# A change to a kernel

A Trainium2 kernel in Tile. Each change is traced through the code before it is run; then its result is given, and at the end why.

## The inputs

From the reference program:

~~~python
D_MODEL = 1024
BATCH = 1
SEQ = 1024
DEPTH = 1
DEC_BATCH = 8
DEC_SEQ = 8
PAST_LEN = 4096
PAGE_SIZE = 128
HEAD_DIM = 64
ATTN_W = D_MODEL // 2
CONV_W = D_MODEL // 4
POOL_W = D_MODEL - ATTN_W - CONV_W
MIX_W = ATTN_W + CONV_W + POOL_W
N_Q_HEADS = ATTN_W // HEAD_DIM
N_KV_HEADS = 2
Q_PER_KV = N_Q_HEADS // N_KV_HEADS
KV_W = N_KV_HEADS * HEAD_DIM
N_BRANCH = 3
CONV_HEADS = CONV_W // HEAD_DIM
CONV_K = 3
CONV_BUF = CONV_K - 1
POOL_WINDOWS = (2, 4, 8, 16)
POOL_GROUPS = len(POOL_WINDOWS)
POOL_GW = POOL_W // POOL_GROUPS
POOL_BUF = max(POOL_WINDOWS) - 1
CMP_BLOCK = 32
CMP_STRIDE = 16
SLC_BLOCK = 64
N_SLC = 16
WINDOW = 512
SLC_QBLOCK = 64
WIN_QBLOCK = 128
FFN_HIDDEN = -(-(8 * D_MODEL) // (3 * 256)) * 256
IN_WIDTHS = (ATTN_W,) + (KV_W,) * 6 + (N_Q_HEADS * N_BRANCH,) + (CONV_W,) * 3 + (POOL_W,)
IN_W = sum(IN_WIDTHS)
IN_SPLITS = tuple(np.cumsum(IN_WIDTHS)[:-1].tolist())
EPS = 1e-6
NEG = -1e30
FORCE = 1e4
ATTN_SCALE = HEAD_DIM ** -0.5
~~~

The reference program's inputs, by name, type and shape:

~~~text
x_prompt: float32 [1, 1024, 1024]
x_sample: float32 [8, 8, 1024]
cache_nsa_kv: float32 [1, 320, 128, 4, 2, 64]
state_win_kv: float32 [1, 8, 512, 2, 2, 64]
state_conv: float32 [1, 8, 2, 256]
state_pool: float32 [1, 8, 15, 256]
page_table: int32 [8, 32]
c_prompt: float32 [1, 1024]
c_sample: float32 [8, 1024]
norm_mix: float32 [1, 1024]
norm_ffn: float32 [1, 1024]
w_ada: float32 [1, 1024, 6144]
b_ada: float32 [1, 6144]
w_in: float32 [1, 1024, 2328]
w_out: float32 [1, 1024, 1024]
q_norm: float32 [1, 64]
k_norm: float32 [1, 3, 64]
cmp_pe: float32 [1, 2, 32, 64]
cmp_w1: float32 [1, 2, 2048, 64]
cmp_w2: float32 [1, 2, 64, 64]
conv_w: float32 [1, 3, 256]
conv_bias: float32 [1, 256]
pool_w: float32 [1, 4, 64, 64]
pool_scale: float32 [1, 256]
w_up: float32 [1, 1024, 5632]
w_down: float32 [1, 2816, 1024]
~~~

## The kernel

This version passes the check below. Parts that the changes do not touch are left out, as marked.

~~~python
from contextlib import ExitStack
import concourse.bass as bass
import concourse.tile as tile
from concourse import mybir
from concourse._compat import with_exitstack
F32 = mybir.dt.float32
F32R = mybir.dt.float32r
BF16 = mybir.dt.bfloat16
I32 = mybir.dt.int32
AF = mybir.ActivationFunctionType
OP = mybir.AluOpType
AX = mybir.AxisListType
PSUM = bass.MemoryType.PSUM
DRAM = bass.MemoryType.DRAM
P = 128
D = 1024
KT = D // P
SEQ = 1024
# ... lines 19 to 23 left out
HALF = 272
# ... lines 25 to 57 left out
class Kernel:
# ... lines 59 to 72 left out
    def run(self, *tasks):
        for prio, gen in tasks:
            self.spawn(prio, gen)
        while self.tasks:
            now = self.t["pe"]
            task = min((x for x in self.tasks if x[1] + MARGIN <= now), key=lambda x: x[0](), default=None)
            if task is None:
                task = min(self.tasks, key=lambda x: x[1])
                self.t["pe"] = max(now, task[1])
            try:
                task[1] = next(task[2]) or 0.0
            except StopIteration:
                self.tasks.remove(task)
# ... lines 86 to 93 left out
    def take(self, tag):
        f = self.free[tag]
        f.remove(min(f))
        return self.bank(tag)
# ... lines 98 to 129 left out
    def evac(self, out, in_, n, ready=None):
        r = self.t["pe"] if ready is None else ready
        if max(self.t["act"], r) + 0.06 + n * 0.00083 <= max(self.t["dve"], r) + 0.07 + n * 0.00104:
            self.nc.scalar.activation(out, in_, AF.Copy)
# ... lines 134 to 142 left out
    def split(self, hi, lo, src, n, ready=0.0, eng="dve"):
        self.last_hi = self.nc.scalar.activation(hi, src, AF.Copy)
        r = self.use("act", 0.09 + n * 0.00084, ready)
        return self.combine(lo, src, hi.bitcast(F32), OP.subtract, n, r, eng)
    def bank(self, tag="b"):
        return self.ps.tile([P, 512], F32, name="bank", tag=tag, bufs=self.tags[tag])
# ... lines 149 to 157 left out
    def constants(self):
# ... lines 159 to 167 left out
        nc.sync.dma_start(self.pt, i["ptab"])
        self.load = load
        ident = c.tile([P, P], F32, name="ident")
        nc.gpsimd.memset(ident, 0.0)
        nc.gpsimd.affine_select(out=ident, in_=ident, compare_op=OP.not_equal, fill=1.0, base=0,
                                pattern=[[-1, P]], channel_multiplier=1)
        self.ident = ident
        self.mean_d = c.tile([P, P], F32, name="mean_d")
        nc.vector.memset(self.mean_d, 1.0 / D)
        self.mean_h = c.tile([P, P], F32, name="mean_h")
        nc.vector.memset(self.mean_h, 0.0)
        nc.vector.memset(self.mean_h[0:64, 0:64], 1.0 / 64)
        nc.vector.memset(self.mean_h[64:128, 64:128], 1.0 / 64)
        self.eps = c.tile([P, 1], F32, name="eps")
        nc.vector.memset(self.eps, EPS)
        self.kgain = load("kgain", [P, 3])
        self.pe = load("peT", [P, 2, KT, 2])
        self.w2 = load("w2", [P, 64])
    def constants2(self):
        nc, c, load = self.nc, self.c, self.load
        self.bada = load("bada", [P, 6, KT])
        self.norm1 = load("norm1", [P, KT])
# ... lines 190 to 206 stand in the diff
            for k, wd in enumerate((2, 4, 8, 16)):
                h = slice(64 * (k % 2), 64 * (k % 2) + 64)
                nc.vector.tensor_scalar(pm[h, k // 2], pc[h], float(wd), None, op0=OP.min)
            nc.vector.reciprocal(self.pcnt, pm)
    def masks(self, c):
        nc = self.nc
        with self.pool("ctmp") as tp:
            z = tp.tile([P, P], F32, name="z")
            nc.gpsimd.memset(z, 0.0)
            def mask(out, n, pattern, base, cm, op):
                m = tp.tile([P, P], F32, name="m", bufs=3)
                nc.gpsimd.affine_select(out=m[:, :n], in_=z[:, :n], compare_op=op, fill=NEG, base=base,
                                        pattern=pattern, channel_multiplier=cm)
                nc.vector.tensor_copy(out, m[:, :n])
            self.m_slc = c.tile([P, SEQ], BF16, name="m_slc")
            nc.gpsimd.memset(self.m_slc, 0.0)
            mask(self.m_slc[:, SEQ - P:], P, [[-1, P]], 0, 1, OP.is_ge)
            self.m_edge = c.tile([P, 5 * P], BF16, name="m_edge")
            nc.gpsimd.memset(self.m_edge, 0.0)
            mask(self.m_edge[:, :P], P, [[1, P]], 0, -1, OP.is_gt)
            nc.vector.tensor_copy(self.m_edge[:, 4 * P:], self.m_slc[:, SEQ - P:])
            self.m_cmp = c.tile([P, 63], BF16, name="m_cmp")
# ... lines 229 to 234 left out
    def constants3(self, c):
        nc = self.nc
        tp = c
        ti = tp.tile([P, 1], I32, name="ti")
        nc.gpsimd.iota(ti, pattern=[[0, 1]], base=0, channel_multiplier=1)
        t7 = tp.tile([P, 1], I32, name="t7")
        nc.vector.tensor_scalar(t7, ti, 7, None, op0=OP.bitwise_and)
        tv = tp.tile([P, 1], F32, name="tv")
        nc.vector.tensor_copy(tv, t7)
        di = tp.tile([P, P], I32, name="di")
        nc.gpsimd.iota(di, pattern=[[1, P]], base=P, channel_multiplier=-1)
        d7 = tp.tile([P, P], I32, name="d7")
        nc.vector.tensor_scalar(d7, di, 7, None, op0=OP.bitwise_and)
        eq = tp.tile([P, P], F32, name="eq")
# ... lines 249 to 254 left out
        a = tp.tile([P, 4, 64], F32, name="a")
# ... lines 256 to 258 left out
        ge = tp.tile([P, 4, 64], F32, name="ge")
        nc.vector.tensor_scalar(ge, a, 0.0, None, op0=OP.is_ge)
        ok = tp.tile([P, 4, 64], F32, name="ok")
# ... lines 262 to 264 left out
        w = tp.tile([P, 8], F32, name="w")
# ... lines 266 to 270 left out
        si = tp.tile([P, 4, 2, 8, 8], F32, name="si")
# ... lines 272 to 276 left out
        hi = tp.tile([P, 8], F32, name="hi")
        for b2 in range(2):
            nc.gpsimd.iota(hi[64 * b2:64 * b2 + 64], pattern=[[-8, 8]], base=0, channel_multiplier=1,
                           allow_small_or_imprecise_dtypes=True)
        hg = tp.tile([P, 8], F32, name="hg")
        nc.vector.tensor_scalar(hg, hi, 0.0, None, op0=OP.is_ge)
        self.hind = c.tile([P, 8], F32, name="hind")
        nc.vector.scalar_tensor_tensor(self.hind, hi, 7.0, hg, op0=OP.is_le, op1=OP.mult)
    def square_sum(self, pool, ss, x, k, n, ready, width=384, eng="dve"):
        nc = self.nc
        sq = ss if k == 0 else pool.tile([P, width], F32, name="n_t", bufs=3)
        nc.scalar.activation(sq[:, :n], x, AF.Square)
        r = self.use("act", 0.09 + n * 0.00084, ready, table="silu")
        if k:
            r = self.combine(ss[:, :n], ss[:, :n], sq[:, :n], OP.add, n, r, eng)
        return r + 0.1
    def ordered(self, eng, f):
        with self.tc.issue_after(self.order[eng].ins) if eng in self.order else ExitStack():
            self.order[eng] = f()
        return self.order[eng]
    def front(self, h, np_, ap, tp):
        nc, i = self.nc, self.i
        self.order = {}
        A = lambda *a, **k: self.ordered("act", lambda: nc.scalar.activation(*a, **k))
        V = lambda name, *a, **k: self.ordered("dve", lambda: getattr(nc.vector, name)(*a, **k))
        M = lambda *a: self.ordered("pe", lambda: self.mm(*a))
        X = lambda dst, src: self.ordered("sp", lambda: nc.sync.dma_start(dst, src))
        ct = ap.tile([P, KT, 32], F32, name="ct")
        nc.scalar.dma_start(ct, i["cT"])
        self.sc = self.c.tile([P, KT, 32], F32, name="sc")
# ... lines 307 to 313 stand in the diff
        work = lambda: np_.tile([P, 384], F32, name="n_t", bufs=2)
        size = [384, 384, SEQ - CHUNKS[2][0]]
        def x_load(c):
            c0, n = CHUNKS[c]
            X(x[c], i["xT"][:, :, c0:c0 + n])
        def ada_load(y):
            wada[y] = []
            for g in range(4):
                t = ap.tile([P, 2, 256], F32, name="wada", bufs=12)
                X(t, i["wada"][(4 if y < 4 else 0) + g, :, y % 4 * 2:y % 4 * 2 + 2, :])
                wada[y].append(t)
        def token_load(y):
            raw.append(self.stream_tile().rearrange("p a b -> p (a b)")[:, 0:1120].rearrange("p (k m) -> p k m", k=4))
            X(raw[y], i["wtok"][:, y * 4:y * 4 + 4])
        def ada(y, acc):
            for k in range(2):
                for g in range(4):
                    M(acc[32 * g:32 * g + 32, 0:256], self.sc[:, y % 4 * 2 + k, :], wada[y][g][:, k, :],
                      y % 4 + k == 0, y % 4 + k == 4)
            del wada[y]
        def ada_rows(acc):
            t = ap.tile([P, 256], F32, name="ada_s")
            A(t, acc[:, 0:256], AF.Copy)
            return t
        def ada_turn(t, r):
            tr = self.bank()
            for j in range(2):
                self.ordered("pe", lambda: self.tr(tr[:, j * P:(j + 1) * P], t[:, j * P:(j + 1) * P]))
            for j in range(2):
                V("tensor_tensor", self.mod[:, r].rearrange("p (g j) b -> p j g b", j=2)[:, j],
                  tr[:, j * P:(j + 1) * P].rearrange("p (g m) -> p g m", m=32)[:, :, 0:9],
                  self.bada[:, r].rearrange("p (g j) -> p j g", j=2)[:, j][:, :, None].to_broadcast([P, 4, 9]), op=OP.add)
        def square(c, k):
            n = CHUNKS[c][1]
            t = ss if k == 0 else work()[:, :n]
            A(t[:, :n], x[c][:, k, :n], AF.Square)
            if k:
                V("tensor_tensor", ss[:, :n], ss[:, :n], t, op=OP.add)
        def hi(c, k):
            A(h[c][0][:, k, :size[c]], x[c][:, k, :size[c]], AF.Copy)
        def lo(c, k):
            V("tensor_tensor", h[c][1][:, k, :size[c]], x[c][:, k, :size[c]], h[c][0][:, k, :size[c]].bitcast(F32),
              op=OP.subtract)
        def starts(c):
            return 0, P, CHUNKS[c][1] - P
        def sums(c):
            m = self.bank()
            for q, a in enumerate(starts(c)):
                M(m[:, q:q + 1], ss[:, a:a + P], self.mean_d[:, 0:1], True, True)
            A(rt[c], m[:, 0:3], AF.Sqrt, bias=self.eps[:, 0:1])
            V("reciprocal", rt[c], rt[c])
            b = self.pair384(1)
            V("tensor_copy", b.rearrange("p (q m) -> p q m", q=3), rt[c][:, :, None].to_broadcast([P, 3, P]))
            return b
        def spread(c, b):
            n = CHUNKS[c][1]
            m = self.bank()
            for q, a in enumerate(starts(c)):
                z = slice(starts(c)[q - 1] + P - a if q else 0, P)
                M(m[:, a + z.start:a + P], b[z, q * P:q * P + P], self.ident[z, z], True, True)
            rs[c] = self.pair384(2 + c % 2)
            A(rs[c][:, :n], m[:, :n], AF.Copy)
        def scaled(c, k):
            n = size[c]
            V("scalar_tensor_tensor", x[c][:, k, :n], x[c][:, k, :n], s[:, k, 0:1], rs[c][:, :n], op0=OP.mult, op1=OP.mult)
        def hi2(c, k):
            A(h[c][0][:, k, :size[c]], x[c][:, k, :size[c]], AF.Identity, bias=sh[:, k, 0:1])
        def lo2(c, k):
            V("scalar_tensor_tensor", h[c][1][:, k, :size[c]], x[c][:, k, :size[c]], sh[:, k, 0:1],
              h[c][0][:, k, :size[c]].bitcast(F32), op0=OP.add, op1=OP.subtract)
        w = [tp.tile([P, KT, 280], F32R, name="wt_" + z) for z in ("hi", "lo")]
        def token(j, ks=range(KT), acc=None):
            acc = self.bank() if acc is None else acc
            c, a = j // 3, j % 3 * P
            for k in ks:
                for u, v in ((0, 0), (0, 1), (1, 0)):
                    M(acc[:, :280], h[c][u][:, k, a:a + P], w[v][:, k], k == u == v == 0, k == KT - 1 and u == 1)
            return acc
# ... lines 392 to 398 stand in the diff
        x_load(0)
        for y in range(3):
            ada_load(y)
        ss = self.pair384(0)
        for k in range(KT):
            square(0, k)
            hi(0, k)
            lo(0, k)
        acc = self.bank()
        ada(0, acc)
        ada_load(3)
        token_load(0)
        token_load(1)
        x_load(1)
        ada(1, acc)
        x_load(2)
        ada_load(4)
        ada(2, acc)
        b = sums(0)
        ada(3, acc)
        t = ada_rows(acc)
# ... lines 420 to 493 stand in the diff
        for d, a, n in ((self.vt, 0, 256), (self.gates, 256, 24)):
# ... lines 495 to 504 stand in the diff
        self.table = "sigmoid"
    def compress_setup(self, pool):
        nc = self.nc
        self.w1 = self.stream_tile()
        w1 = self.w1.rearrange("p a (b m) -> p (a b) m", m=P)
        self.w1 = w1
        with self.tc.issue_after(self.order["sp"].ins):
            nc.sync.dma_start(w1, self.i["w1"].rearrange("p v k m -> p (v k) m"))
            for x in range(2):
                self.compress_load(x)
        yield self.use("dma", 2.9, self.t["pe"]) + 2.5
        acc = yield from self.bank_of("b")
        with self.tc.issue_after(self.tok_last.ins):
            for kv in range(2):
                for k in range(KT):
                    self.mm(acc[:, 2 * kv:2 * kv + 2], w1[:, kv * KT + k, :], self.pe[:, kv, k, :], k == 0, k == KT - 1)
        pa = pool.tile([P, 4], F32, name="pe_a")
        nc.vector.tensor_copy(pa, acc[:, 0:4])
        self.give("b", self.use("dve", 0.1, self.t["pe"]))
        self.pec = self.c.tile([P, 1], F32, name="pec")
        pv = pool.tile([P, 1], F32, name="pe_v")
# ... lines 526 to 582 left out
    def compress_evac(self, uv, vt, pre, half, n=16):
# ... lines 584 to 586 left out
        for g in range(2):
            vg = vt.rearrange("p g (n c) -> p g n c", c=8)[:, g, dst]
            nc.scalar.activation(vg[0:64], src[64:128, 0, g], AF.Copy)
            nc.scalar.activation(vg[64:128], src[0:64, 1, g], AF.Copy)
# ... lines 591 to 599 left out
        raw = self.stream_tile()
# ... lines 601 to 619 left out
    def compress_post(self, pool, b, vt, pre, r, w=256):
# ... lines 621 to 642 left out
        nc.scalar.activation(ko, o[0][:, 0:w], AF.Copy)
# ... lines 644 to 671 left out
    def weights(self, pool, srcs, bufs=2, raw_bufs=2, lo_eng="dve"):
# ... lines 673 to 681 left out
        def split():
            i = st["s"]
            if i < len(srcs):
# ... lines 685 to 687 left out
                hi = pool.tile([P, D], F32R, name="w_hi", bufs=bufs)
                lo = pool.tile([P, D], F32R, name="w_lo", bufs=bufs)
                r = self.split(hi, lo, t, D, at, lo_eng)
                v = lambda a: a.rearrange("p (k m) -> p k m", m=P)
                st["hl"][i] = (v(hi), v(lo), r)
# ... lines 693 to 700 left out
    def project(self, w, h, ch, n, acc=None, ks=range(KT)):
        acc = self.bank() if acc is None else acc
# ... lines 703 to 706 left out
    def head_norm(self, pool, out, acc, n, gain, tag="b", done=None):
# ... lines 708 to 724 left out
    def conv_steps(self, pool, j):
# ... lines 726 to 732 left out
        r = lambda a, np_, n: a[:, np_:n].rearrange("p (b t) -> p b t", t=NT)
        def cg(ch, acc):
            c0, n = CHUNKS[ch]
            cgs[ch] = pool.tile([P, 384], F32, name="cgs", bufs=3)
            nc.scalar.activation(cgs[ch][:, :n], acc, AF.Copy)
            self.use("act", 0.09 + n * 0.00084, self.t["pe"])
        def ch_(ch, acc):
            c0, n = CHUNKS[ch]
            np_ = min(n, SEQ - c0)
            nc.vector.tensor_tensor(u[:, 2 + c0:2 + c0 + np_], acc[:, :np_], cgs[ch][:, :np_], op=OP.mult)
            y = ys[ch] = pool.tile([P, 384], F32, name="cy", bufs=3)
            parts = [(y[:, :np_], lambda k: u[:, c0 + k:c0 + k + np_])]
            if np_ < n:
                nc.vector.tensor_tensor(us[:, :, 2:], r(acc, np_, n), r(cgs[ch], np_, n), op=OP.mult)
                parts.append((r(y, np_, n), lambda k: us[:, :, k:k + NT]))
# ... lines 748 to 761 left out
    def pooling_steps(self, pool, j):
# ... lines 763 to 774 left out
        def step(ch, acc):
            c0, n = CHUNKS[ch]
            np_ = min(n, SEQ - c0)
            nc.scalar.activation(e[:, 15 + c0:15 + c0 + np_], acc[:, :np_], AF.Copy)
            if np_ < n:
                nc.scalar.activation(es[:, :, 15:], acc[:, np_:n].rearrange("p (b t) -> p b t", t=NT), AF.Copy)
# ... lines 781 to 783 left out
        def finish(r):
# ... lines 785 to 788 left out
            def double(dst, src, sh, rows):
                nc.vector.tensor_tensor(dst[rows, sh:], src[rows, sh:], src[rows, :E - sh], op=OP.add)
                nc.vector.tensor_copy(dst[rows, :sh], src[rows, :sh])
# ... lines 792 to 801 left out
            for g, sg in enumerate((s, s2)):
# ... lines 803 to 805 left out
                nc.vector.tensor_tensor(f[r_], sg[r_, 15:31], self.pcnt[r_, j], op=OP.mult)
                nc.vector.tensor_tensor(f[r_], f[r_], e[r_, 15:31], op=OP.subtract)
                nc.vector.scalar_tensor_tensor(e[r_, 15:], sg[r_, 15:], iw, e[r_, 15:], op0=OP.mult, op1=OP.subtract)
                nc.vector.tensor_copy(e[r_, 15:31], f[r_])
            yield self.use("dve", 4.0) + 0.3
            for c0, n in CHUNKS:
                m = self.bank()
                np_ = min(n, SEQ - c0)
                self.mm(m[:, :np_], pw, e[:, 15 + c0:15 + c0 + np_], True, True)
                if np_ < n:
                    self.mm(m[:, np_:n], pw, es[:, :, 15:], True, True)
                y = pool.tile([P, 384], F32, name="py")
                nc.scalar.activation(y[:, :n], m[:, :n], AF.Copy, scale=self.poolsc[:, j:j + 1])
                self.use("act", 0.22 + n * 0.001, self.t["pe"])
                nc.scalar.dma_start(self.mix_d[:, 6 + j, c0:c0 + n], y[:, :n])
            self.pooled += 1
        return step
    def input_projection(self, h):
        nc = self.nc
        zp_ = self.pool("zout", "left")
        zp = zp_.__enter__()
        self.vt = zp.tile([P, 9, 256], F32, name="vt_")
# ... lines 828 to 838 stand in the diff
        yield from self.hold(lambda: self.ahead)
        hn_, hn, pp_ = self.ahead
        zq_ = self.pool("zq", "left")
        self.q = zq_.__enter__().tile([P, 4, T], F32, name="q")
        self.zout = (zq_, zp_)
        order = ["kc", "vc", "cg0", "ch0", "bg0", "cg1", "ch1", "bg1", "p0", "ks", "p1", "kw", "q0", "q1", "q2", "q3"]
        self.ada2 = self.pool("ada2", "left")
        self.ada_pool = self.ada2.__enter__()
        with self.pool("z", "left") as z:
            load, split, get = self.weights(z, [self.i["win"][ORDER.index(n)] for n in order], raw_bufs=2, bufs=2)
            def tiles(names, step):
                for nm in names:
                    w = get()
                    load()
                    for ch, (c0, n) in enumerate(CHUNKS):
                        yield max(w[2], max(self.h_at[ch]))
                        if nm in PINNED:
                            heads = self.heads
                            acc = self.project(w, h, ch, n, None, range(KT // 2))
                            yield from self.hold(lambda: self.heads > heads)
                            with self.tc.issue_after(self.last_mean.ins):
                                self.project(w, h, ch, n, acc, range(KT // 2, KT))
# ... lines 861 to 866 left out
            def kcv(nm, ch, acc, c0, n):
                self.evac(self.kcv[:, nm == "vc", c0:c0 + n], acc, n)
            def qk(nm, ch, acc, c0, n):
                if nm[0] == "q":
                    out, gain, done = self.q[:, int(nm[1]), c0:c0 + n], self.qgain[:, 0:1], None
                else:
                    j = int(nm == "kw")
                    out, gain = self.ksw[:, j, c0:c0 + n], self.kgain[:, 1 + j:2 + j]
                    done = lambda: nc.gpsimd.dma_start(self.o["kskwT"][:, j, c0:c0 + n], out)
                self.spawn(0, self.head_norm(hn, out, acc, n, gain, done=done))
            load()
            load()
            split()
            self.spawn(0.5, self.late_ada())
            yield from tiles(["kc", "vc"], kcv)
            yield from self.hold(lambda: self.formed == 1)
            pp_.__exit__(None, None, None)
            nc.gpsimd.dma_start(self.o["kcvcT"], self.kcv)
            z0 = self.z_steps
            self.spawn(lambda: 0.9 if self.octets <= PACE * (self.z_steps - z0) else 1.5, self.compress_more())
            with self.pool("conv") as cv:
                for j in range(2):
# ... lines 889 to 894 stand in the diff
                    step = self.pooling_steps(pl, j)
                    yield from tiles(["p" + str(j)], lambda nm, ch, acc, c0, n: step(ch, acc))
                    yield from tiles(names, qk)
                    yield from self.hold(lambda: self.pooled > j)
            with self.pool("pre") as pp:
                self.spawn(0.6, self.more_ahead(pp))
                yield from tiles(["q0", "q1", "q2", "q3"], qk)
                yield from self.hold(lambda: self.formed == 3)
            yield from self.hold(lambda: self.prompt_at and self.heads == 18 and 5 in self.ada_at)
            hn_.__exit__(None, None, None)
        self.ada2.__exit__(None, None, None)
    def first_ahead(self):
        yield from self.hold(lambda: self.front_done)
        hn_, pp_ = self.pool("hn"), self.pool("pre")
        self.ahead = hn_, hn_.__enter__(), pp_
        yield from self.up_weights_ahead(pp_.__enter__(), 0)
    def more_ahead(self, pool):
        for j in range(1, AHEAD_W):
            yield from self.up_weights_ahead(pool, j)
    def up_weights_ahead(self, pool, j):
        nc = self.nc
        raw = pool.tile([P, 2, D], F32, name="p_raw")
# ... lines 917 to 935 left out
    def late_ada(self):
# ... lines 937 to 950 left out
        for i, (r, k) in enumerate(steps):
# ... lines 952 to 962 left out
            for h in range(2):
# ... lines 964 to 971 left out
                for j in range(2):
                    for x in range(2):
                        v = tr[:, j * P + 64 * x:j * P + 64 * x + 64].rearrange("p (q m) -> p q m", m=32)
                        nc.vector.tensor_tensor(mod[:, h, j, x], v[:, :, 0:9],
                                                bada[:, h, j, x][:, :, None].to_broadcast([P, 2, 9]), op=OP.add)
                self.give(tag, self.use("dve", 0.8, self.t["pe"]))
            if r == 4:
                nc.vector.scalar_tensor_tensor(self.s2, self.mod[:, 4], 1.0,
                                               self.norm2[:, :, None].to_broadcast([P, KT, 9]), op0=OP.add, op1=OP.mult)
# ... lines 981 to 990 left out
        self.acc = None
# ... lines 992 to 1002 left out
    def scores(self, pool, u, j, half, br):
# ... lines 1004 to 1009 left out
        if br == "slc":
            kj, off = 0, (0 if j < 7 else 64)
            seg = [(1, 64 - off, ns)] + ([(0, 0, nc_)] if j < 7 else [])
            lo, hi, mask, m0 = off, 64 + ns, self.m_slc, SEQ - ns - 64
        else:
            kj, off = 1, 64 + w0
            seg = [(2, 0, nw)] + ([(0, nw, nc_)] if j == 7 else [])
            lo, hi = 64 + w0, 64 + ns
            mask, m0 = (self.m_edge, -64 - w0) if j >= 4 else (self.m_slc, SEQ - ns - 64)
        cut = [lo, hi] if hi - lo <= 512 else [lo, lo + (hi - lo + 127) // 128 * 64, hi]
# ... lines 1020 to 1030 left out
        Pt = pool.tile([P, 4, SEQ], F32, name="P", bufs=2)
        ready = 0.0
        K = self.K[kj]
        for hl in range(2):
# ... lines 1035 to 1037 left out
            for x, (pieces, parts) in enumerate(banks):
# ... lines 1039 to 1045 left out
                for g in range(2):
                    t[g] = self.t["pe"] + 0.1
                    for (y, col, p0, n, mk) in parts:
                        z = x if y == 0 else 0
                        self.last_evac = nc.vector.tensor_tensor_reduce(out=Pt[:, 2 * g + hl, col:col + n], in0=S[g][:, p0:p0 + n], in1=mk,
                                                       scale=-1.0, scalar=3e38, op0=OP.add, op1=OP.min,
# ... lines 1052 to 1057 left out
            for y, (b, col, n) in enumerate(seg):
                sy = st[:, :, y]
                for g in range(2):
                    Ps = Pt[:, 2 * g + hl, col:col + n]
                    nc.scalar.activation(Ps, Ps, AF.Exp, scale=-1.0, bias=sy[:, g, 0:1], accum_out=sy[:, g, 1:2])
                    ta = self.use("act", 0.14 + n * 0.00042, t[g] + 0.1, table="exp")
                nc.vector.reciprocal(sy[:, :, 2:3], sy[:, :, 1:2])
                if b == 0 and j == 0:
                    nc.vector.tensor_tensor(sy[:, :, 2:3], sy[:, :, 2:3], self.rowok[:, :, None].to_broadcast([P, 2, 1]), op=OP.mult)
                gate = self.gates[:, j].rearrange("p (g c) -> p g c", g=2)[:, :, 3 * r + b:3 * r + b + 1]
# ... lines 1068 to 1078 left out
    def values(self, pool, u, j, half, br, Pt, seg, ready):
# ... lines 1080 to 1094 left out
        A = self.acc
        q = []
        last = tiles[-1][0]
        def pv():
            pt, _, some = q.pop(0)
            self.together([lambda x=x, n=n, v=v, col=col, g=g: self.mm(
                A[64 * g:64 * g + 64, 0:256], v[g], pt[:n, x, 2 * g:2 * g + 2],
# ... lines 1102 to 1133 left out
        if br == "win":
            o = pool.tile([P, 2, P], F32, name="mo", bufs=2)
            nc.scalar.activation(o, A[:, 0:256].rearrange("p (r q) -> p r q", r=2), AF.Copy)
# ... lines 1137 to 1153 left out
    def sample_select(self, pool, p, st):
        nc = self.nc
        part = pool.tile([P, 12, P], F32, name="part", bufs=2)
        nm = pool.tile([P, 12], F32, name="nm", bufs=2)
        den = pool.tile([P, 12], F32, name="den", bufs=2)
        st.update(part=part, nm=nm, den=den)
# ... lines 1160 to 1179 left out
        for j, x in enumerate((8, 10)):
            nc.vector.tensor_tensor_reduce(out=sn[:, j], in0=S2[:, 64 * j:64 * j + 64], in1=self.m_new[:, p],
                                           scale=-1.0, scalar=3e38, op0=OP.add, op1=OP.min, accum_out=nm[:, x:x + 1])
        for j, x in enumerate((8, 10)):
            nc.scalar.activation(sn[:, j], sn[:, j], AF.Exp, scale=-1.0, bias=nm[:, x:x + 1], accum_out=den[:, x:x + 1])
# ... lines 1185 to 1195 left out
        self.mm(g[:, 0:24], self.sel[:, p], self.gates[:, 8], True, True)
# ... lines 1197 to 1201 left out
        nc.vector.tensor_tensor(ga, g[:, 0:24].rearrange("p (h b) -> p b h", b=3),
                                self.hind[:, None, :].to_broadcast([P, 3, 8]), op=OP.mult)
# ... lines 1204 to 1223 left out
        nc.scalar.activation(ct[:, 0:2], tr[:, 0:256].rearrange("p (h c) -> p h c", h=2), AF.Copy)
        nc.scalar.activation(ct[64:128, 2:4], tr[0:64, 256:512].rearrange("p (h c) -> p h c", h=2), AF.Copy)
# ... lines 1226 to 1234 left out
        nc.scalar.activation(part[:, 11], o[:, 0:P], AF.Copy)
# ... lines 1236 to 1241 left out
        nc.vector.tensor_copy(part[:, 8:11:2], o[:, 0:256].rearrange("p (h c) -> p h c", h=2))
# ... lines 1243 to 1267 left out
    def sample_attention(self, pool):
# ... lines 1269 to 1276 left out
        for u in range(36):
# ... lines 1278 to 1292 left out
            if x < 8:
                i1 = st["bias"][:, 8 * x:8 * x + 8][:, :, None].to_broadcast([P, 8, 64])
                nc.vector.tensor_tensor_reduce(out=v(e), in0=v(S[:, 0:512]), in1=i1, scale=-1.0, scalar=3e38,
                                               op0=OP.add, op1=OP.min, accum_out=st["nm"][:, nx:nx + 1])
            else:
                nc.vector.tensor_tensor_reduce(out=e, in0=S[:, 0:512], in1=self.m_win, scale=-1.0, scalar=3e38,
# ... lines 1299 to 1301 left out
            nc.scalar.activation(e, e, AF.Exp, scale=-1.0, bias=st["nm"][:, nx:nx + 1],
# ... lines 1303 to 1306 left out
    def sample_values(self, pool, u, st, kv, e, nx, ready, src):
# ... lines 1308 to 1320 left out
        self.give("a", self.evac(st["part"][:, nx], o[:, 0:P], P))
# ... lines 1322 to 1327 left out
    def sample_combine(self, pool, st, p):
        nc = self.nc
        nm, den, part, gr = st["nm"], st["den"], st["part"], st["gr"]
# ... lines 1331 to 1336 left out
        for x, (a, b) in enumerate(br):
            nc.scalar.activation(w[:, a:b], nm[:, a:b], AF.Exp, scale=-1.0, bias=ds_[:, x:x + 1])
# ... lines 1339 to 1346 left out
        nc.vector.tensor_scalar(o, part[:, 11], gr[:, 0:1], None, op0=OP.mult)
        for c in range(11) if p < 3 else (8, 10, 0, 1, 2, 3, 4, 5, 6, 7, 9):
            nc.vector.scalar_tensor_tensor(o, part[:, c], w[:, c:c + 1], o, op0=OP.mult, op1=OP.add)
# ... lines 1350 to 1397 left out
    def residual(self, out, acc, m, c0, n, gate, x, pool):
        nc = self.nc
        np_ = min(n, SEQ - c0)
        nc.vector.scalar_tensor_tensor(out[:, :np_], acc[:, :np_], gate[:, m, 0:1], x[:, :np_], op0=OP.mult, op1=OP.add)
        if np_ < n:
            r = lambda a: a[:, np_:n].rearrange("p (b t) -> p b t", t=NT)
            tmp = pool.tile([P, NB, NT], F32, name="r_t", bufs=2)
            nc.vector.tensor_tensor(tmp, r(acc), gate[:, m, 1:9][:, :, None].to_broadcast([P, NB, NT]), op=OP.mult)
            nc.vector.tensor_tensor(r(out), r(x), tmp, op=OP.add)
        return self.use("dve", 0.13 + np_ * 0.00104 + (0.27 if np_ < n else 0), self.t["pe"] + 0.1)
# ... lines 1408 to 1417 left out
    def piece(self, pool, src, ready, eng="dve", names=("w_hi", "w_lo"), bufs=9):
        hi = pool.tile([P, 512], F32R, name=names[0], bufs=bufs)
        lo = pool.tile([P, 512], F32R, name=names[1], bufs=bufs)
        v = (lambda a: a) if len(src.shape) == 2 else self.halves
        r = self.split(v(hi), v(lo), src, 512, ready, eng)
        return hi, lo, r
# ... lines 1424 to 1427 left out
    def output_projection(self, wp, pool, nt, x1, opened):
# ... lines 1429 to 1434 left out
        raw, ws, mx, parts = [], [], self.mix0, {}
# ... lines 1436 to 1452 left out
        def mix(n=1):
            for _ in range(n):
                c, k0, t, at = mx.pop(0)
                with self.tc.issue_after(self.w_hi.ins) if c else ExitStack():
                    for k in range(2):
                        hi = pool.tile([P, HALF], F32R, name="mh", bufs=17)
                        lo = pool.tile([P, HALF], F32R, name="ml", bufs=17)
                        r = self.split(hi, lo, t[:, k], HALF, at)
                        parts[c, k0 + k] = (hi, lo, r)
# ... lines 1462 to 1478 left out
        for cs in groups:
            ss = {c: nt.tile([P, HALF], F32, name="n_ss", bufs=2) for c in cs}
            for m in range(KT):
                w = ws.pop(0)
                load()
                for c in cs:
                    yield max(w[0][2], parts[c, 0][2])
                    acc = self.bank()
# ... lines 1487 to 1494 left out
                    if c == 0 and m == 2:
                        with self.tc.issue_after(done.ins):
                            self.sample_store(3, self.bank(), self.co, self.smo)
# ... lines 1498 to 1509 left out
    def late_norm(self, nt, ch, x1, ss, ready):
        nc = self.nc
        c0, n = QUARTERS[ch]
        np_ = min(n, SEQ - c0)
# ... lines 1514 to 1516 left out
        self.mm(m[:, :n], self.mean_d, ss, True, True)
# ... lines 1518 to 1523 left out
        s, sh = self.s2, self.mod[:, 3]
        for x in range(KT):
# ... lines 1526 to 1529 left out
            if np_ < n:
                v = t[:, np_:n].rearrange("p (b t) -> p b t", t=NT)
                nc.vector.tensor_tensor(v, v, s[:, k, 1:9][:, :, None].to_broadcast([P, NB, NT]), op=OP.mult)
                nc.vector.tensor_tensor(v, v, sh[:, k, 1:9][:, :, None].to_broadcast([P, NB, NT]), op=OP.add)
                r = self.use("dve", 0.3)
            nc.scalar.activation(t[:, :np_], t[:, :np_], AF.Identity, scale=s[:, k, 0:1], bias=sh[:, k, 0:1])
# ... lines 1536 to 1539 left out
    def operands(self, pool, nt, p, i, x1, H):
        if p:
            hi, lo = [pool.tile([P, 7, HALF], F32R, name=f"b_{x}{i}") for x in ("hi", "lo")]
            hi, lo = [[a[:, y] for y in range(7)] for a in (hi, lo)]
        else:
            if i == 0:
                self.first = [[pool.tile([P, 4, HALF], F32R, name=f"b_{x}{y}") for x in ("hi", "lo")] for y in range(7)]
            hi, lo = [[self.first[y][x][:, i] for y in range(7)] for x in range(2)]
# ... lines 1548 to 1551 left out
        src = {4: (B21, B11, OP.subtract), 5: (B22,), 2: (B11,), 1: (B11, B22, OP.add), 3: (B12, B22, OP.subtract),
               7: (B21, B22, OP.add), 6: (B11, B12, OP.add)}
        H[p, i] = (hi, lo)
        for y, x in enumerate(PRODUCTS):
# ... lines 1556 to 1559 left out
            self.op_at[p] = self.split(hi[y], lo[y], t, HALF, r)
# ... lines 1561 to 1563 left out
    def up_operands(self, ra, rb):
        A11, A12 = ra[:, 0:512], ra[:, 512:1024]
        A21, A22 = rb[:, 0:512], rb[:, 512:1024]
        return {4: (A22,), 5: (A11, A12, OP.add), 2: (A21, A22, OP.add), 1: (A11, A22, OP.add), 3: (A11,),
                7: (A12, A22, OP.subtract), 6: (A21, A11, OP.subtract)}
# ... lines 1569 to 1589 left out
    def up(self, fp, j, p, W, H, step):
        nc = self.nc
        bank = {}
        g = self.pair(0 if (j, p) == (0, 1) else p + 2 * (j % 2 == 0))
        t1 = lambda name: fp.tile([P, HALF], F32, name=name, bufs=1)
        for y, x in enumerate(PRODUCTS):
            key = {4: "b", 5: "c", 2: "b", 1: "a", 3: "c", 7: "a", 6: "c"}[x]
            first = key not in bank
            yield max(W[y][2], self.op_at[p] if y == 0 else 0.0)
            if first:
                bank[key] = self.bank()
            acc = bank[key][:, :HALF]
# ... lines 1602 to 1605 left out
            b = bank["b"][:, :HALF]
            r = self.t["pe"]
            dve = lambda o, s, z, op: nc.vector.tensor_tensor(o, s, z, op=op)
            if x == 4:
                m4 = t1("f_m")
                nc.scalar.activation(m4, acc, AF.Copy)
                self.use("act", 0.32, r)
            elif x == 5:
                w5 = m4
                dve(w5, m4, acc, OP.subtract)
# ... lines 1616 to 1620 left out
            elif x == 3:
# ... lines 1622 to 1624 left out
                dve(v, v, b, OP.subtract)
# ... lines 1626 to 1641 left out
    def down_operands(self, pool, j, p, g, r):
# ... lines 1643 to 1648 left out
        def form(x, a, b):
            u, v = {5: ("A", 0), 6: ("A", 1), 7: ("C", 0), 4: ("C", 1)}[x]
# ... lines 1651 to 1653 left out
            self.combine(T[x], a, T[b] if isinstance(b, int) else b, OP.subtract, HALF, r, "pool")
# ... lines 1655 to 1667 left out
        self.forming += [lambda f=f, v=v: f(*v) for f, v in (
            (form, (5, B1[:, 1], B1[:, 0])), (form, (7, B2[:, 1], B1[:, 1])), (parts, (B1[:, 0:1], 0)),
            (form, (6, B2[:, 1], 5)), (form, (4, B2[:, 0], 6)), (parts, (B2, 1)), (parts, ("A", 3)), (parts, ("C", 5)))]
# ... lines 1671 to 1685 left out
        raw = {}
# ... lines 1687 to 1732 left out
    def down_plan(self):
# ... lines 1734 to 1736 left out
        raw, temp = {}, {}
# ... lines 1738 to 1748 left out
        def form(x, e):
# ... lines 1750 to 1757 left out
            for z in range(q):
# ... lines 1759 to 1761 left out
                else:
                    w = self.wts.tile([P, 512], F32, name="w_s", bufs=2)
                    at = self.combine(w, t[:, z], X[:, z], OP.subtract if x == 3 else OP.add, 512, r, "pool")
# ... lines 1765 to 1767 left out
                hi, lo = [pool.tile([P, 512], F32R, name=nm, bufs=bufs) for nm in names]
                if x == 7:
                    self.nc.scalar.activation(hi, w, AF.Copy, scale=-1.0)
                    at = self.use("act", 0.52, at)
                    self.nc.vector.scalar_tensor_tensor(lo, w, -1.0, hi.bitcast(F32), op0=OP.mult, op1=OP.subtract)
                    self.use("dve", 0.6, at)
                else:
                    self.split(hi, lo, w, 512, at)
                self.d_w[x, 2 * e + z] = hi, lo
# ... lines 1777 to 1779 left out
        def update(e):
            X = self.d_x[:, 2 * e:2 * e + groups[e][1]]
            t, r = raw["b", e]
            for z in range(groups[e][1]):
                self.combine(X[:, z], t[:, z], X[:, z], OP.subtract, 512, r, "pool")
# ... lines 1785 to 1830 left out
    def x1_back(self, c, h):
        n = min(HALF, SEQ - c * HALF)
        with self.tc.issue_after(self.g_load.ins):
            self.nc.sync.dma_start(self.x2[c][:, 4 * h:4 * h + 4, :n], self.x1_d[:, 4 * h:4 * h + 4, c * HALF:c * HALF + n])
# ... lines 1835 to 1837 left out
    def down_run(self, dp):
        nc = self.nc
        self.dp = dp
        x2 = self.x2 = {}
        self.d_x = dp.tile([P, 11, 512], F32, name="d_x")
        for c in range(4):
            x2[c] = dp.tile([P, KT, HALF], F32, name=f"x2{c}")
        xs = dp.tile([P, KT, NS], F32, name="x2s")
        n3 = SEQ - 3 * HALF
        bank = {}
        s = 0
        self.down_pump(s)
        def done(m, c):
            t = x2[c][:, m]
            if c == 3:
                v = t[:, n3:].rearrange("p (b t) -> p b t", t=NT)
                nc.vector.tensor_tensor(v, v, self.mod[:, 5, m, 1:9][:, :, None].to_broadcast([P, NB, NT]), op=OP.mult)
# ... lines 1855 to 1857 left out
        def out(x, p, i):
            m, c = {2: (i, 0), 1: (i, 0), 6: (i, 1), 7: (4 + i, 1), 4: (4 + i, 0), 5: (4 + i, 1), 3: (i, 1)}[x]
            c += 2 * p
            self.down_gate(x2[c][:, m], bank["xyyyyzz"[(2, 1, 6, 7, 4, 5, 3).index(x)], p][i][:, :HALF], m, c)
            if x in (1, 4, 5, 3):
                done(m, c)
        for f, (x, p) in enumerate(self.d_phases):
            key = "xyyyyzz"[(2, 1, 6, 7, 4, 5, 3).index(x)], p
            new = x in (2, 1, 5)
            if new:
                bank[key] = [self.bank() for _ in range(4)]
            last = f == len(self.d_phases) - 1
            def product(i, k):
                w, g = self.d_w[x, k], self.d_g[f, k]
                c = slice(P * i, P * i + P)
                self.mm3(bank[key][i][:, :HALF], (w[0][:, c], w[1][:, c]), g, new and k == 0, k == 10, not new)
# ... lines 1874 to 1880 left out
            for k in range(11):
# ... lines 1882 to 1885 left out
                if f == 1 and k == 5:
                    nc.gpsimd.memset(x2[3][:, :, n3:], 0.0)
# ... lines 1888 to 1964 left out
    def build(self):
# ... lines 1966 to 1975 left out
        self.raw = {}
# ... lines 1977 to 1981 left out
        self.constants()
        self.base = self.ctx.enter_context(self.pool("base", "left"))
        self.pairs = 0
        self.co = self.base.tile([P, P], F32, name="co3")
        self.smo = self.base.tile([P, 4, 2, NT], F32, name="smo3")
        st_ = self.pool("stream", "left")
        self.stream = st_.__enter__()
        cp_ = self.pool("cmp", "left")
        self.cp = cp = cp_.__enter__()
        kp_ = self.pool("kv")
        kp = kp_.__enter__()
        self.kv = kp.tile([P, 4, T], F32, name="kv_")
        self.ksw, self.kcv = self.kv[:, 0:2], self.kv[:, 2:4]
        self.kcp = kp.tile([P, 64], F32, name="kcp")
        hp_ = self.pool("h")
        hp = hp_.__enter__()
        h = [(hp.tile([P, KT, n], F32R, name=f"h_hi{c}"), hp.tile([P, KT, n], F32R, name=f"h_lo{c}"))
             for c, (_, n) in enumerate(CHUNKS)]
        self.mix_d = self.dram.tile([P, 8, T], F32, name="mix_d")
        self.w_d = self.dram.tile([AHEAD_W, P, 7, 2, 512], F32, name="w_d")
        self.formed = 0
        self.w1 = None
# ... lines 2004 to 2010 stand in the diff
        self.psum_phase("ps_s", {"S": 6, "a": 2})
        self.cmp_tags = ("S", "a")
        with self.pool("att", "left") as ap:
            self.K = [[ap.tile([P, 64 + SEQ], F32R, name=f"k{x}{j}") for x in "hl"] for j in range(2)]
            with ExitStack() as opened:
                self.run((0, self.attention(ap, kp_, opened)), (3, self.sample(opened, cp, range(EARLY, NB))))
        for p in self.zout:
            p.__exit__(None, None, None)
        cp_.__exit__(None, None, None)
        st_.__exit__(None, None, None)
        self.psum_phase("ps_f", {"b": 8})
        self.x1_d = self.dram.tile([P, KT, T], F32, name="x1_d")
        self.g_d = self.dram.tile([P, 2, 7, NH // 2, 2, HALF], F32, name="g_d")
        self.g_r = self.dram.tile([P, 2, 7, 2, HALF], F32, name="g_r")
        self.hidden = {}
        self.gs = None
        self.forming = []
        self.stores = []
        self.steps = 0
        self.run((1, self.tail()))
        self.ps_ctx.__exit__(None, None, None)
# ... lines 2032 to 2034 left out
def layout(inp):
# ... lines 2036 to 2049 left out
    d["qgain"] = c(np.tile(f["q_norm"][0], 2)[:, None])
# ... lines 2051 to 2055 left out
    gates = w[:, 1280:1304]
# ... lines 2057 to 2063 left out
    d["wtok"] = feat(np.concatenate([vs, vw, gates], 1))
# ... lines 2065 to 2086 left out
    raw = pool[:, :, 0:2].reshape(NPOOL, 8, 8, 2, 2, 2, 64)
    raw = raw.transpose(0, 3, 6, 4, 2, 5, 1).reshape(NPOOL, P, 256)
# ... lines 2089 to 2143 left out
~~~

## The check

Each version is built for the chip and then run in the instruction-level simulator with its race detector on. The run must end, and the outputs must be finite and agree with the reference within bounds. A version can fail by a data race, a semaphore race, a deadlock, NaN or inf, wrong values, a read of memory that it has not written, or a refusal by the build. The simulator fills memory that was never written with NaN and refuses most reads of bytes that still belong to an earlier tile. Tile gives a tile its slot at its first write; tiles of one tag take their slots in the order in which the code first writes them, while other ready work may be reordered; a deadlock over slots is found when the kernel is built.

## Change 1, to the kernel above

~~~diff
--- before.py
+++ after.py
@@ -190,17 +190,17 @@
         self.norm2 = load("norm2", [P, KT])
         qg = load("qgain", [P, 1])
         self.qgain = c.tile([P, 1], F32, name="qgain_s")
-        nc.vector.tensor_scalar(self.qgain, qg, 0.125, None, op0=OP.mult)
+        self.qgain_raw = qg
         self.convw = load("convw", [P, 2, 3])
         self.convb = load("convb", [P, 2])
         self.poolsc = load("poolsc", [P, 2])
         self.mod = c.tile([P, 6, KT, 9], F32, name="mod")
+        self.pcnt = c.tile([P, 2, 16], F32, name="pcnt")
         self.s1 = c.tile([P, KT, 9], F32, name="s1")
         self.s2 = c.tile([P, KT, 9], F32, name="s2")
     def pool_counts(self):
         nc, c = self.nc, self.c
         with self.pool("ctmp") as tp:
-            self.pcnt = c.tile([P, 2, 16], F32, name="pcnt")
             pc = tp.tile([P, 16], F32, name="pc")
             nc.gpsimd.iota(pc, pattern=[[1, 16]], base=1, channel_multiplier=0, allow_small_or_imprecise_dtypes=True)
             pm = tp.tile([P, 2, 16], F32, name="pm")
@@ -307,7 +307,7 @@
         A(self.sc, ct, AF.Silu)
         x = [np_.tile([P, KT, 384], F32, name="x0"),
              self.kv.rearrange("p v t -> p (v t)")[:, 0:KT * 384].rearrange("p (k t) -> p k t", k=KT),
-             np_.tile([P, KT, 320], F32, name="x2")]
+             tp.tile([P, KT, 320], F32, name="x2")]
         rt = [np_.tile([P, 3], F32, name=f"n_rt{c}") for c in range(3)]
         s, sh = self.s1, self.mod[:, 0]
         wada, raw, rs = {}, [], {}
@@ -392,7 +392,7 @@
         def out(j, acc):
             r = rt[j // 3][:, j % 3:j % 3 + 1]
             A(self.vt[:, j, 0:256], acc[:, 0:256], AF.Copy, scale=r)
-            V("tensor_scalar", self.gates[:, j, :], acc[:, 256:280], r, None, op0=OP.mult)
+            A(self.gates[:, j, :], acc[:, 256:280], AF.Copy, scale=r)
         def run(f, c, ks):
             for k in ks:
                 f(c, k)
@@ -420,74 +420,80 @@
         ada_turn(t, 1)
         V("scalar_tensor_tensor", s, self.mod[:, 1], 1.0, self.norm1[:, :, None].to_broadcast([P, KT, 9]),
           op0=OP.add, op1=OP.mult)
-        spread(0, b)
         ada_load(5)
         ada_load(6)
         for k in range(KT):
             A(w[0][:, k], raw[k // 4][:, k % 4], AF.Copy, scale=s[:, k, 0:1])
             V("scalar_tensor_tensor", w[1][:, k], raw[k // 4][:, k % 4], s[:, k, 0:1], w[0][:, k].bitcast(F32),
               op0=OP.mult, op1=OP.subtract)
-        out(0, token(0))
-        run(hi, 1, range(5))
+        spread(0, b)
+        t0 = token(0)
+        run(hi, 1, range(4))
         run(lo, 1, range(4))
+        out(0, t0)
+        run(hi, 1, range(4, 8))
+        run(lo, 1, range(4, 8))
+        run(scaled, 0, range(8))
         out(1, token(1))
-        run(hi, 1, range(5, 8))
-        run(lo, 1, range(4, 8))
         ss = self.pair384(0)
-        run(square, 1, range(2))
-        out(2, token(2))
-        run(square, 1, range(2, 8))
-        b = sums(1)
+        run(square, 1, range(4))
+        t2 = token(2)
+        out(2, t2)
+        run(square, 1, range(4, 8))
         acc = self.bank()
         ada(4, acc)
         ada_load(7)
         t3 = token(3)
-        run(scaled, 0, range(8))
+        b = sums(1)
+        run(hi, 2, range(4))
+        run(lo, 2, range(4))
+        ada(5, acc)
         spread(1, b)
         out(3, t3)
-        run(hi, 2, range(8))
-        run(lo, 2, range(8))
-        ada(5, acc)
+        run(hi, 2, range(4, 8))
+        run(lo, 2, range(4, 8))
         ada(6, acc)
         out(4, token(4))
         ss = self.pair384(0)
-        run(square, 2, range(8))
+        run(square, 2, range(4))
         ada(7, acc)
         t = ada_rows(acc)
         t5 = token(5, range(4))
         ada_turn(t, 0)
+        run(square, 2, range(4, 8))
         token(5, range(4, 8), t5)
         self.tok_last = self.order["pe"]
         out(5, t5)
         b = sums(2)
         run(hi2, 0, range(8))
-        run(lo2, 0, range(8))
+        run(lo2, 0, range(4))
         spread(2, b)
         t6 = token(6)
         v = x[2][:, :, SEQ - CHUNKS[2][0]:]
         r3 = lambda a: a.rearrange("p k (b t) -> p k b t", t=NT)
         bc = lambda a: a[:, :, 1:9][:, :, :, None].to_broadcast([P, KT, NB, NT])
+        sb = work()[:, 0:32 * KT].rearrange("p (k m) -> p k m", m=32)
+        V("tensor_copy", sb, sh[:, :, 0:1].to_broadcast([P, KT, 32]))
         V("tensor_tensor", v, v, rs[2][:, None, 256:320].to_broadcast([P, KT, NS]), op=OP.mult)
         V("tensor_tensor", r3(v), r3(v), bc(s), op=OP.mult)
         V("tensor_tensor", r3(v), r3(v), bc(sh), op=OP.add)
-        sb = work()[:, 0:32 * KT].rearrange("p (k m) -> p k m", m=32)
-        V("tensor_copy", sb, sh[:, :, 0:1].to_broadcast([P, KT, 32]))
+        run(lo2, 0, range(4, 8))
         out(6, t6)
+        m = self.bank()
+        for y in range(2):
+            for g in range(4):
+                M(m[32 * g:32 * g + 32, 0:280], sb[:, 4 * y + g], raw[y][:, g], y == 0, y == 1)
+        t7 = token(7)
+        part = work()[:, 0:280]
+        A(part, m[:, 0:280], AF.Copy)
         acc = self.bank()
         for k in range(KT):
             M(acc[64:128, 0:280], v[:, k], raw[k // 4][:, k % 4], k == 0, k == KT - 1)
         m = self.bank()
-        for y in range(2):
-            for g in range(4):
-                M(m[32 * g:32 * g + 32, 0:280], sb[:, 4 * y + g], raw[y][:, g], y == 0, y == 1)
-        V("memset", self.gates[0:64, 8], 0.0)
-        V("tensor_copy", self.gates[64:128, 8], acc[64:128, 256:280])
+        M(m[:, 0:280], self.mean_d, part, True, True)
+        out(7, t7)
+        A(self.gates[64:128, 8], acc[64:128, 256:280], AF.Copy)
         A(self.vt[64:128, 8, 0:256], acc[64:128, 0:256], AF.Copy)
-        part = work()[:, 0:280]
-        A(part, m[:, 0:280], AF.Copy)
-        out(7, token(7))
-        m = self.bank()
-        M(m[:, 0:280], self.mean_d, part, True, True)
         run(scaled, 1, range(8))
         run(hi2, 1, range(8))
         run(lo2, 1, range(8))
@@ -495,10 +501,10 @@
             V("scalar_tensor_tensor", d[:, 0:8], m[:, None, a:a + n].to_broadcast([P, 8, n]), float(D // 32), d[:, 0:8],
               op0=OP.mult, op1=OP.add)
         run(scaled, 2, range(8))
+        A(h[2][0][:, :, 256:320], v, AF.Copy)
+        V("tensor_tensor", h[2][1][:, :, 256:320], v, h[2][0][:, :, 256:320].bitcast(F32), op=OP.subtract)
         run(hi2, 2, range(8))
         run(lo2, 2, range(8))
-        A(h[2][0][:, :, 256:320], v, AF.Copy)
-        V("tensor_tensor", h[2][1][:, :, 256:320], v, h[2][0][:, :, 256:320].bitcast(F32), op=OP.subtract)
         nc.gpsimd.dma_start(self.o["vtok"][0:8].rearrange("j p f -> p j f"), self.vt[:, 0:8])
         nc.gpsimd.dma_start(self.o["vtok"][8, 64:128], self.vt[64:128, 8])
         A(self.gates, self.gates, AF.Sigmoid)
@@ -828,11 +834,13 @@
         self.gates = zp.tile([P, 9, 24], F32, name="gates")
         self.vcp = zp.tile([64, P], F32, name="vcp")
         self.spawn(0.6, self.first_ahead())
+        nc.gpsimd.memset(self.gates[0:64, 8], 0.0)
         with self.pool("tok", "left") as tp:
             with self.pool("norm") as np_:
                 with self.pool("ada") as ap:
                     self.front(h, np_, ap, tp)
         self.front_done = True
+        nc.vector.tensor_scalar(self.qgain, self.qgain_raw, 0.125, None, op0=OP.mult)
         self.t.update(pe=56.0, act=58.0, dve=64.0, pool=50.0, dma=45.0)
         self.h_at = [[50.0] * KT, [60.0] * KT, [66.0] * KT]
         yield 0.0
@@ -889,6 +897,7 @@
                     st = dict(zip(("cg", "ch", "bg"), self.conv_steps(cv, j)))
                     yield from tiles([n + str(j) for n in ("cg", "ch", "bg")],
                                      lambda nm, ch, acc, c0, n: st[nm[:2]](ch, acc))
+            self.pool_counts()
             with self.pool("pooling") as pl:
                 self.pooled = 0
                 for j, names in ((0, ["ks"]), (1, ["kw"])):
@@ -2004,7 +2013,6 @@
         self.post_free = True
         self.selected = 0
         self.constants2()
-        self.pool_counts()
         early = lambda: 0.9 if self.octets * 30 < EARLY * 4 * self.z_steps else 2
         self.run((1, self.input_projection(h)), (early, self.compress(cp, range(EARLY), 1)))
         hp_.__exit__(None, None, None)
~~~

### Trace

1. Hunks in order.
 - `constants2`: the qgain multiply is dropped and `qgain_raw` kept; the `pcnt` tile is declared here instead of in `pool_counts`.
 - `front`: `x2` ([P, 8, 320] F32, 10240 bytes a partition) moves from `np_` to `tp`.
 - `out`: the scaled copy of `gates` moves from VectorE to ScalarE.
 - Body of `front`: `spread(0)`, `scaled(0)`, `sums(1)`, the hi/lo/square runs, `ada(5)`, `sb`, `lo2(0)`, the bias matmuls, `t7`, `part` and the `v` matmuls are reordered. The gates memset goes, and the gates copy of row block 8 moves to ScalarE.
 - End of `front`: the `h[2][..., 256:320]` writes come before `hi2(2)`.
 - `input_projection`: a GpSimd memset of `gates[0:64, 8]` before `front`, the qgain multiply after it, and `pool_counts()` between the conv and pooling pools.
 - `build`: the early `pool_counts()` call is removed.

2. qgain. The writer is now `nc.vector.tensor_scalar(self.qgain, self.qgain_raw, 0.125, ...)` after `front`. The printed reader is `qk`, with `self.qgain[:, 0:1]` for names starting with "q". These run under `tiles(["q0", ...])`, and `input_projection` reaches them only past the first `yield 0.0`, which follows the write. The compression path keeps `kgain`. Does the raw tile last? `load` returns tiles such as `norm1` that live in the same way, and the read comes before any reuse that is printed. The body of `load` is left out. The name and value agree.

3. pcnt. Printed readers are in `finish` of `pooling_steps`: `self.pcnt[r_, j]`. The steps are made inside `with self.pool("pooling")`, and `self.pool_counts()` stands just before that block. It is ordinary code without a yield, so iota, the four `min` writes and the reciprocal are all traced before any pooling step. `ctmp` opens after `conv` closes and closes before `pooling` opens, so it nests where `pooling` does; it needs only 64 + 128 bytes before padding. `pm[h, k // 2]` covers k = 0..3, hence both halves of both columns, before the reciprocal reads all of `pm`.

4. x2 in `tp`. Total bytes while both pools are open do not change: 10240 leave the right stack and enter the left. `tp` is opened around `np_` and closes after it, so the tile outlives every use in `front`. No printed code after `front` reads `x[2]`.

5. gates. Does any part stay unwritten before `A(self.gates, self.gates, AF.Sigmoid)`? Columns 0..7 come from `out(0)`..`out(7)`; column 8 on partitions 64..127 from the ScalarE copy; partitions 0..63 from the GpSimd memset, which is SBUF only and so legal for that engine. The scale operand `r` is a [P, 1] slice of `rt`; the Trainium skill's ScalarE page allows a per-partition pointer scale, and PSUM reads are open to ScalarE. The later bias add `d[:, 0:8]` is traced after `out(7, t7)`. All 9 columns are covered.

6. Tile reuse of `pair384`. Indices: ss 0, b 1, rs 2 + c % 2. Assuming a repeated index reuses storage, walk the trace.
 - b: `sums(0)` writes it, `spread(0)` reads it; `sums(1)` follows that, then `spread(1)`, then `sums(2)` and `spread(2)`.
 - rs: `spread(0)` gives index 2, read by `scaled(0)` for 8 k, long before `spread(2)` takes 2 again. `spread(1)` gives 3, read by `scaled(1)` at the end, with no other taker.
 - ss: chunk 0 ends at `sums(0)`. Chunk 1 gets k 0..3, then 4..7, then `sums(1)` after `t3`. Only after `out(4)` is `ss` rebound, for chunk 2, with squares 0..3, 4..7, then `sums(2)`. The closures read the current `ss`, so rebinding before `sums(1)` would have been a fault; it comes after.
 Each old tile's last access precedes the next tile's first write.

7. Operands of the tokens.
 - First trip: `token(0)` reads `h[0]` and `w`, written before it. `out(0, t0)` uses `rt[0]`.
 - Middle: `token(3)` needs all of `h[1]`; hi/lo ran for 0..3 and 4..7 before `out(1)`. `out(3)` needs `rt[1]`; `sums(1)` now follows `t3` but precedes `out(3)`.
 - Last: `token(6)` and `token(7)` need `h[2]`; its halves finish before `ada(6)`. `rt[2]` comes from `sums(2)`.
 Raw x must be whole until hi, lo and square are done: chunk 0's all precede `scaled(0)`; chunk 1's square ends before `sums(1)`, `scaled(1)` is at the end; `v` is altered only after `square(2)`. `hi2(0)` overwrites `h[0]` after `token(2)` and after `scaled(0)`, and reads `sh` after `ada_turn(t, 0)`. `lo2(0)` in two halves still follows its `hi2`.

8. Could the fixed per-engine order close a cycle? `ordered` chains each engine in trace order. A cycle needs an instruction waiting on one traced later, such as a slot release. wada: 12 slots, 4 per y. Loads 0, 1, 2 fill them; 3 after `ada(0)`, 4 after `ada(1)`, 5 and 6 after `ada(3)`, 7 after `ada(4)`; the live set then is 5, 6, 7 = 12. `n_t` has 2: in the squares each is consumed at once; later `sb` takes one, `part` the other, and nothing follows. Every wait points backwards.

9. PSUM banks. Around `t3`: the ada `acc`, `t3`, and one `m` for `sums` or `spread`: 3 live. At `ada_turn`: `t5` and `tr`. At the end: `m` (bias) and `t7`; `part` frees `m`; then `t7`, `acc` and the new `m`: 3. The old order also had the ada `acc`, `t3` and the `m` of `spread(1)` live together, so the peak stays 3. The phase's bank count is left out, but the need does not rise.

10. Accumulation. The bias groups write quadrants `m[32 * g:...]`, started at y = 0 and ended at y = 1, one group per quadrant of the bank. The PSUM page of the Trainium skill calls groups in different quadrants of one bank independent. `t7` lies in another tile, so its start cannot clear them. `acc[64:128]` runs k = 0..7 unbroken.

11. Values of the bias. `sb` copies `sh` to 32 columns, 8 × 32 = 256 of 384. `mean_d` sums 4 groups × 32 equal rows over 1024; the factor `D // 32` = 32 restores the sum. `m` at the loop is the `mean_d` result, since the `m` of `sums` and `spread` is local to them.

12. `h[2][..., 256:320]` comes from `v`, while `scaled(2)`, `hi2(2)` and `lo2(2)` touch only 0..255 (`size[2]` = 256). The swap changes no value.

13. Weighing: no fault was found. The riskiest change is the delayed `sums(1)` with `ss` rebound around it; it closes because `ss = self.pair384(0)` for chunk 2 stands after `out(4, token(4))`. The late `pcnt` closes at the call before `with self.pool("pooling")`. What remains is in hidden helpers. The forecast is a pass.

Verdict before the run: it passes the check (chance of passing: 88 in 100).

### Result

The version passed the check.

## Why change 1 passed

A near version read memory that it had not written, or went out of bounds:

~~~text
RuntimeError: Attempt to read data for sbuf tensor h_lo2_108 (id: 23) accessed memory that's uninitialized
~~~

From that version to this one:

~~~diff
--- before.py
+++ after.py
@@ -452,4 +452,5 @@
         out(3, t3)
         run(hi, 2, range(4, 8))
+        run(lo, 2, range(4, 8))
         ada(6, acc)
         out(4, token(4))
~~~

The change splits the preparation of chunk 2 into two halves, `run(hi, 2, range(4))` / `run(lo, 2, range(4))` and, after `out(3, t3)`, `run(hi, 2, range(4, 8))` / `run(lo, 2, range(4, 8))`. The near version loses a write here.

`lo(c, k)` writes `h[c][1][:, k, :size[c]]`, so for chunk 2 columns 0..255 of one k. `token(6)` and `token(7)` have c = 6 // 3 = 7 // 3 = 2 and read `h[c][u][:, k, a:a + P]` for all 8 k and u = 0 and 1. The only other writes to those low-half columns are `run(lo2, 2, range(8))`, traced after both tokens.

The near version lacks `run(lo, 2, range(4, 8))`, and its message names `h_lo2_108` as uninitialized. The message gives no reading instruction. The likely one is the `token(6)` matmul at k = 4, u = 1. With the line present, each k of `h_lo2` is written before `token(6)`.

The deciding rule, that this read of never-written memory is refused, comes from the check and the message; the missing write comes from the code.

On a chip. No chip run of this version is shown, and a pass in the simulator leaves that open.

The trace in hindsight. The forecast was right. Step 7 decided it: it requires `h[2]` whole for `token(6)` and `token(7)` and notes that the halves finish before `ada(6)`, which the near version breaks for the low half, k 4..7. Step 13 ranks `sums(1)` riskiest instead, a ranking the near run does not bear out.

Step 6 guesses that a repeated `pair384` index reuses storage; steps 2 and 9 lean on the left-out body of `load` and the left-out bank count; step 4's stack sides are partly unprinted. The pass settles these doubts for this build and simulator only.

To carry over. When a loop over k is split into halves and moved among other work, check for each buffer, hi and lo separately, that the ranges still cover every k before the first matmul that reads it; a later rewrite of the same bytes does not count.
